# A change to a kernel

A Trainium2 kernel in Tile. Each change is traced through the code before it is run; then its result is given, and at the end why.

## The inputs

From the reference program:

~~~python
D_MODEL = 1024
BATCH = 1
SEQ = 2048
DEPTH = 1
DEC_BATCH = 1
DEC_SEQ = 2048
PAST_LEN = 128
HEAD_DIM = 64
A_HEADS = 8
A_KV_HEADS = 2
A_GROUP = A_HEADS // A_KV_HEADS
B_HEADS = 8
A_WIDTH = A_HEADS * HEAD_DIM
A_KV_WIDTH = A_KV_HEADS * HEAD_DIM
B_WIDTH = B_HEADS * HEAD_DIM
MIX_WIDTH = A_WIDTH + B_WIDTH
WINDOW = 128
A_BLOCK = 128
ROT_DIM = HEAD_DIM // 4
ROPE_THETA = 500000.0
GRID_W = 64
NA_ROWS_MAX = 8
NA_COLS = 16
NA_COL_BLOCK = 16
NA_KEY_COLS = 32
NA_N_COL_BLOCKS = GRID_W // NA_COL_BLOCK
PLE_DIM = 256
EPS = 1e-6
IN_WIDTHS = (A_WIDTH, A_KV_WIDTH, A_KV_WIDTH, A_WIDTH, B_WIDTH, B_WIDTH, B_WIDTH, B_WIDTH)
IN_WIDTH = sum(IN_WIDTHS)
IN_SPLITS = [int(v) for v in np.cumsum(IN_WIDTHS)[:-1]]
kernel_name = 'hymba_style_window_gqa_neighbourhood_encoder'
_drawn_inputs = setup_inputs
def setup_inputs(seed: int = 0) -> dict:
    key = jax.random.key(seed)
    ks = jax.random.split(key, 16)
    f32 = jnp.float32
    nrm = jax.random.normal
    return {
        'x_prompt': nrm(ks[0], (BATCH, SEQ, D_MODEL), f32),
        'x_sample': nrm(ks[1], (DEC_BATCH, DEC_SEQ, D_MODEL), f32),
        'p_prompt': nrm(ks[2], (DEPTH, BATCH, SEQ, PLE_DIM), f32),
        'p_sample': nrm(ks[3], (DEPTH, DEC_BATCH, DEC_SEQ, PLE_DIM), f32),
        'norm_w': 1.0 + 0.02 * nrm(ks[4], (DEPTH, D_MODEL), f32),
        'w_in': nrm(ks[5], (DEPTH, D_MODEL, IN_WIDTH), f32) * D_MODEL ** -0.5,
        'q_norm_a': 1.0 + 0.02 * nrm(ks[6], (DEPTH, HEAD_DIM), f32),
        'k_norm_a': 1.0 + 0.02 * nrm(ks[7], (DEPTH, HEAD_DIM), f32),
        'sink_a': 0.5 * nrm(ks[8], (DEPTH, A_HEADS), f32),
        'q_norm_b': 1.0 + 0.02 * nrm(ks[9], (DEPTH, HEAD_DIM), f32),
        'k_norm_b': 1.0 + 0.02 * nrm(ks[10], (DEPTH, HEAD_DIM), f32),
        'rpb_b': 0.1 * nrm(ks[11], (DEPTH, B_HEADS, 2 * NA_ROWS_MAX - 1, 2 * NA_COLS - 1), f32),
        'w_out': nrm(ks[12], (DEPTH, MIX_WIDTH, D_MODEL), f32) * MIX_WIDTH ** -0.5,
        'w_ple': nrm(ks[13], (DEPTH, PLE_DIM, D_MODEL), f32) * PLE_DIM ** -0.5,
        'w_ple_gate': nrm(ks[14], (DEPTH, D_MODEL, D_MODEL), f32) * D_MODEL ** -0.5,
    }
def setup_inputs(seed=0):
    import zlib
    import numpy as np
    out = dict(_drawn_inputs(seed))
    spreads = {}
    factors = {'norm_w': 8.0,
     'q_norm_a': 8.0,
     'k_norm_a': 8.0,
     'sink_a': 8.0,
     'q_norm_b': 8.0,
     'k_norm_b': 8.0,
     'rpb_b': 8.0,
     'p_prompt': 3.543,
     'p_sample': 3.551,
     'w_ple': 3.537,
     'w_ple_gate': 5.069}
    for name, (base, spread) in spreads.items():
        noise = np.random.default_rng([zlib.crc32(name.encode()), seed]).standard_normal(out[name].shape)
        drawn = base * np.exp(spread * noise) if base else spread * noise
        out[name] = jnp.asarray(drawn.astype(out[name].dtype))
    for name, factor in factors.items():
        out[name] = (out[name] * factor).astype(out[name].dtype)
    return out
~~~

## The kernel

This version passes the check below. Parts that the changes do not touch are left out, as marked.

~~~python
from contextlib import ExitStack
from functools import partial
from itertools import chain, islice
import numpy as np
import concourse.bass as bass
import concourse.tile as tile
from concourse import mybir
from concourse.masks import make_identity
F32 = mybir.dt.float32
F32R = mybir.dt.float32r
AF = mybir.ActivationFunctionType
ALU = mybir.AluOpType
AX = mybir.AxisListType
SEQ = 2048
DM = 1024
NT = SEQ // 128
KT = DM // 128
HD = 64
# ... lines 19 to 21 left out
COL_WIN = {0: (0, 24), 1: (8, 32), 2: (24, 32), 3: (40, 24)}
def window(b, cb):
    c0, nc_ = COL_WIN[cb]
    r0, wide, narrow = ROW_WIN[b]
    nr = wide if nc_ == 32 else narrow
    rows = 5 if nr == 15 else 4
    return r0, nr, c0, nc_, rows
# ... lines 29 to 32 left out
def query_rows(b, cb, j):
    r0, _, _, _, rows = window(b, cb)
    k0 = r0 + rows * j
    see = [r for r in range(8) if k0 - 7 <= min(max(8 * b + r - 4, 0), 24) <= k0 + rows - 1]
# ... lines 37 to 46 left out
PSB = {"pj": 3, "sc": 3, "ms": 2}
PSM = {"pt": "sc"}
SB = 5
KA = 33
PX = (14, 20)
PN = (6, 9)
PG = (3, 6)
PV = 21
PD = 9
PC = 6
PA = 4
PW = 13
PR = 14
PB = (26, 30)
TAIL = 8100
HOLD = {"wa": 20, "wb": 12, "wp": 0}
TW = 512
NU = SEQ // TW
AHEAD = 5
CP = 2
KB = 23
PLAN_A = (
    (0.04, 1, "sc", 0), (0.10, 1, "sc", 1), (0.12, 1, "sc", 2), (0.12, 1, "rest", 0), (0.14, 1, "sc", 3),
    (0.14, 1, "rest", 1), (0.14, 0, "po", 0),
    (0.22, 0, "po", 1), (0.34, 0, "po", 2), (0.36, 1, "den", 0), (0.45, 0, "fin", 0), (0.46, 1, "prep", 0),
    (0.75, 1, "pt", 0), (0.79, 1, "pt", 1), (0.88, 1, "pt", 2),
)
PLAN_B = (
    (0.00, 1, "sc", 0), (0.03, 1, "sc", 1), (0.07, 1, "sc", 2), (0.09, 0, "po", 2), (0.11, 1, "sc", 3), (0.16, 0, "po", 3),
    (0.16, 1, "exp", 0), (0.24, 0, "fin", 0), (0.35, 1, "prep", 0),
    (0.45, 1, "pt", 0), (0.52, 1, "pt", 1), (0.60, 1, "pt", 2), (0.66, 1, "po", 0), (0.74, 1, "pt", 3), (0.80, 1, "po", 1),
)
def emit(ctx, tc, io):
    nc = tc.nc
    dram = ctx.enter_context(tc.tile_pool(name="dram", bufs=1, space=bass.MemoryType.DRAM))
    cp = ctx.enter_context(tc.tile_pool(name="const", bufs=1))
    pp = ctx.enter_context(tc.tile_pool(name="psum", bufs=2, space=bass.MemoryType.PSUM))
    def ptile(shape, tag, name):
        tag = PSM.get(tag, tag)
        return pp.tile(shape, F32, tag=tag, name=name, bufs=PSB[tag])
    ident = cp.tile([128, 128], F32, tag="ident", name="ident")
    make_identity(nc, ident)
    rowwise = cp.tile([128, 128], F32, tag="rowwise", name="rowwise")
    nc.gpsimd.tensor_copy(rowwise.rearrange("p (r c) -> p r c", c=16), ident.rearrange("p (c r) -> p r c", r=8))
    nw = cp.tile([128, KT], F32, tag="nw", name="nw")
    nc.scalar.dma_start(nw, io["norm_w"])
    ms_a = cp.tile([128, 2 * NT], F32, tag="ms_a", name="ms_a")
    rs_b = cp.tile([128, 2 * NT], F32, tag="rs_b", name="rs_b")
    hr_b = cp.tile([128, 2 * NT], F32, tag="hr_b", name="hr_b")
# ... lines 96 to 99 left out
    nc.scalar.dma_start(wkt, io["qk_norms"])
# ... lines 101 to 105 left out
    main = ctx.enter_context(tc.tile_pool(name="main", bufs=1))
# ... lines 107 to 111 left out
    def rsqrt(v, y, n):
        nc.gpsimd.tensor_tensor(out=y, in0=v, in1=power.broadcast_to([128, n]), op=ALU.pow)
    copies = []
    def copied(src, rows, width):
        n = src.shape[1]
        d = dram.tile([rows, n], F32, tag=src.tensor.name + "_c", name=src.tensor.name + "_c")
        copies.extend((d[128 * j:128 * j + 128, c:c + width], src[128 * j:128 * j + 128, c:c + width])
                      for c in range(0, n, width) for j in range(rows // 128))
        return d
    def split_w(w, raw, sc, pin=lambda ins: ins):
        if sc is not None:
            pin(nc.scalar.activation(w[:, 0], raw, AF.Copy, scale=sc))
            pin(nc.vector.scalar_tensor_tensor(out=w[:, 1], in0=raw, scalar=sc, in1=w[:, 0].bitcast(F32),
                                               op0=ALU.mult, op1=ALU.subtract))
        else:
            pin(nc.scalar.copy(w[:, 0], raw))
            pin(nc.vector.tensor_tensor(out=w[:, 1], in0=raw, in1=w[:, 0].bitcast(F32), op=ALU.subtract))
# ... lines 129 to 140 left out
    def w_block(half, tag, j):
# ... lines 142 to 146 left out
        c0 = 1280 + 1024 * half + (512 if tag == "wb" else 0)
        return io["w_in"][128 * j:128 * j + 128, c0:c0 + 512]
    def load_w(half, tag):
        ws = []
        hold[0], step[0] = HOLD[tag], 4
        for j in range(KT):
# ... lines 153 to 155 left out
            else:
                raw = w[:, 1].bitcast(F32)
                nc.sync.dma_start(raw, plain_d[half, tag, j])
                jobs.append((f"{tag}{j}", partial(split_w, w, raw, nw[:, j:j + 1], P)))
            ws.append(w)
        return ws
    pre, due = [], []
    def presplit(load):
        if load:
# ... lines 165 to 167 left out
            if to_split:
# ... lines 169 to 171 left out
                due.append((to_split.pop(0), pre[0], 2 + pre[1] % 2))
                key, t, slot = due[0]
                nc.sync.dma_start(t[:, slot].bitcast(F32), w_block(*key))
        elif due:
            key, t, slot = due[0]
            raw, sc = t[:, slot].bitcast(F32), nw[:, key[2]:key[2] + 1]
            if key[0] in ("p", "o"):
                behind(nc.scalar.copy(t[:, 0], raw))
                behind(nc.vector.tensor_tensor(out=t[:, 1], in0=raw, in1=t[:, 0].bitcast(F32), op=ALU.subtract))
            else:
                behind(nc.scalar.activation(t[:, 0], raw, AF.Copy, scale=sc))
                behind(nc.vector.scalar_tensor_tensor(out=t[:, 1], in0=raw, scalar=sc, in1=t[:, 0].bitcast(F32),
                                                      op0=ALU.mult, op1=ALU.subtract))
# ... lines 185 to 188 left out
    def load_first(st, j, c, n):
        k = st.shape[1]
        nc.sync.dma_start(st[:, :, :n], io["w_in"][128 * j:128 * (j + k), c:c + n].rearrange("(j p) c -> p j c", p=128))
        return [st[:, i, :n] for i in range(k)]
    last_pe = []
    def pinned(ins):
        if last_pe:
            tc.add_manual_dep(ins.ins, last_pe.pop().name,
                              mybir.DependencyInfo(mybir.DependencyClass.NoSync, mybir.DependencyReason.DATA),
                              reason="tensor engine order")
        last_pe.append(ins.ins)
    def behind(ins):
        tc.add_manual_dep(ins.ins, last_pe[-1].name,
                          mybir.DependencyInfo(mybir.DependencyClass.NoSync, mybir.DependencyReason.DATA),
                          reason="behind the product")
    def mm(out, lhsT, rhs, start, stop):
        pinned(nc.tensor.matmul(out, lhsT, rhs, start=start, stop=stop))
    def tr(out, in_, eye=ident):
        pinned(nc.tensor.transpose(out, in_, eye))
    def project(ps, xr, w, cost):
        for k in range(KT):
# ... lines 210 to 223 stand in the diff
            yield
# ... lines 225 to 232 stand in the diff
            es = ap.tile([128, 4], F32, tag="es", name="es", bufs=3)
# ... lines 234 to 240 stand in the diff
        nc.gpsimd.tensor_tensor(out=g2, in0=gs.rearrange("p (h d) -> p h d", h=4),
                                in1=rd.unsqueeze(2).broadcast_to([128, 4, HD]), op=ALU.mult)
        sm["g2"] = g2.rearrange("p h d -> p (h d)")
        yield
    def split_q(pqt, q1, q2, part):
        a, z = 64 * part, 64 - 64 * part
        pin = P if part else lambda ins: ins
        pin(nc.scalar.copy(q1[part][a:a + 64], pqt[a:a + 64]))
        yield True
        pin(nc.vector.tensor_tensor(out=q2[part][a:a + 64], in0=pqt[a:a + 64], in1=q1[part][a:a + 64].bitcast(F32),
                                    op=ALU.subtract))
        nc.gpsimd.tensor_copy(q1[part][z:z + 64], q1[part][a:a + 64])
        yield True
    ab_stack = ctx.enter_context(ExitStack())
    ap = ab_stack.enter_context(tc.tile_pool(name="ab", bufs=1))
# ... lines 256 to 260 left out
    def load_block(key, tag, bufs):
        kind, f, i = key
        staged[key] = main.tile([128, 512], F32, tag=tag, name="st" + kind, bufs=bufs)
        if kind == "n":
            s, t = divmod(f, NT)
            src = io["x_n"][s][128 * t:128 * t + 128]
        else:
            src = io["x_a"][f] if f < 2 * NT else io["x_b"][f % (2 * NT)]
        nc.sync.dma_start(staged[key], src[:, 512 * i:512 * i + 512])
    def load_next():
        key = next(loads, None)
        if key is not None:
            load_block(key, "stage", 2)
    xt, stats = {}, {}
    def split(f, i, pin=lambda ins: ins, low=nc.gpsimd):
        if f >= 6 * NT:
            return
        if i == 0:
            xt[f] = main.tile([128, 2, KT, 128], F32R, tag="xr", name="xr", bufs=2)
        raw = staged.pop(("x", f, i)).rearrange("p (k t) -> p k t", k=4)
        hi, lo = (xt[f][:, a, 4 * i:4 * i + 4] for a in range(2))
        pin(nc.scalar.copy(hi, raw))
        low.tensor_tensor(out=lo, in0=raw, in1=hi.bitcast(F32), op=ALU.subtract)
        if f > 1:
            load_next()
    def square(f, i):
# ... lines 287 to 293 left out
        sqr = nc.scalar.activation(xn, xn, AF.Square, accum_out=ssq[:, 10 + i:11 + i])
# ... lines 295 to 303 left out
    warm = ap.tile([128, 512], F32R, tag="ot", name="warm", bufs=2)
    nc.vector.memset(warm.bitcast(F32), 0.0)
    ps = ptile([128, 512], "ms", "pwarm")
    for i in range(8):
        mm(ps, warm[:, :128], warm, True, True)
    wx = big([128, KT, 2, 256], F32R, "wx")
    w_q, w_g = ([main.tile([128, 2, 512], F32R, tag=f"{t}{j}", name=f"{t}{j}", bufs=1) for j in range(KT)]
                for t in ("wa", "wb"))
    st = [main.tile([128, 4, 256], F32, tag="p_t", name="ws", bufs=3) for _ in range(2)]
    raws_x, raws_q, raws_g = [], [], []
    for i in range(2):
        load_block(("x", 0, i), "stage", 2)
        raws_x += load_first(st[0][:, 2 * i:2 * i + 2], 2 * i, 0, 256)
    for i in range(2):
        raws_x += load_first(st[1][:, 2 * i:2 * i + 2], 4 + 2 * i, 0, 256)
    for i in range(2):
        load_block(("x", 1, i), "s", SB)
    raws_q += load_first(main.tile([128, 2, 512], F32, tag="p_t", name="ws", bufs=3), 0, 256, 512)
    raw = ap.tile([128, 4, 512], F32, tag="raw", name="ws", bufs=1)
    raws_q += load_first(raw[:, 0:2], 2, 256, 512)
    for i in range(2):
        load_block(("n", 0, i), "s", SB)
    raws_q += load_first(raw[:, 2:4], 4, 256, 512)
    cs = main.tile([128, 2, NT, 16], F32, tag="s", name="cs", bufs=SB)
    nc.sync.dma_start(cs, io["rope"])
    rw = ap.tile([128, 4, 16], F32, tag="rw", name="rw")
    nc.sync.dma_start(rw, io["rope_w"].partition_broadcast(128))
    for i in range(2):
        split(0, i, low=nc.vector)
# ... lines 333 to 340 left out
    raws_q += load_first(main.tile([128, 2, 512], F32, tag="p_t", name="ws", bufs=3), 6, 256, 512)
# ... lines 342 to 344 left out
        square(0, i)
    for i in range(2):
        square(1, i)
    blocks = [(half, tag, j) for half in range(2) for tag in ("wa", "wb") for j in range(KT)]
    parts_d = {(half, tag, j): dram.tile([128, 2, 512], F32, tag=f"sp_{half}{tag}{j}", name=f"sp_{half}{tag}{j}")
               for half, tag, j in blocks if half == 0 or tag == "wa" or j % 2 == 0}
    for half, tag, j in [("p", m, j) for m in range(2) for j in range(2)] + \
            [("o", name, j) for name in ("a11", "a12", "a22") for j in range(4)]:
        parts_d[half, tag, j] = dram.tile([128, 2, 512], F32, tag=f"sp_{half}{tag}{j}", name=f"sp_{half}{tag}{j}")
    to_split = list(parts_d)
    plain_d = {}
    for key in blocks:
        if key not in parts_d:
            plain_d[key] = dram.tile([128, 512], F32, tag="pl_%d%s%d" % key, name="pl_%d%s%d" % key)
            copies.append((plain_d[key], w_block(*key)))
# ... lines 360 to 366 stand in the diff
        nc.vector.tensor_tensor(out=tab[i // 2][:, i % 2], in0=cs[:, i % 2],
                                in1=rw[:, i].unsqueeze(1).broadcast_to([128, NT, 16]), op=ALU.mult)
    for j in (0, 2):
# ... lines 370 to 376 stand in the diff
    ks_a = big([128, 2, SEQ], F32R, "ks_a")
    vv = big([128, NT, 2, 2, HD], F32R, "vv")
    q2s = []
    for i in range(2):
        t = ap.tile([128, 2, 512], F32R, tag=f"q2{i}", name=f"q2{i}")
        nc.gpsimd.memset(t[64:128, 0].bitcast(F32), 0.0)
        nc.gpsimd.memset(t[0:64, 1].bitcast(F32), 0.0)
        q2s.append(t)
    ks_b, w_b, held = [], {}, {}
    v_d = {(half, s, cb): dram.tile([32, COL_WIN[cb][1], 4, 2, HD], F32, tag=f"v_d{half}{s}{cb}", name=f"v_d{half}{s}{cb}")
           for half in range(2) for s in range(2) for cb in range(4)}
    HS, HG, HN = {PX[0]: 0, PX[1]: 1}, {PG[0]: 0, PG[1]: 1}, {PN[0]: 0, PN[1]: 1}
    late = []
    last = {2 * NT - 2: 48, 4 * NT - 2: 24, 6 * NT - 2: 24}
    HX = {PB[0]: 0, PB[1]: 1}
    def keys_a(kt, t):
        pkt = ptile([128, 128], "ms", "pkt")
        tr(pkt, kt[:, 0:2, :].rearrange("p h d -> p (h d)"))
        c = slice(128 * t, 128 * t + 128)
        for e in range(2):
            a = 64 * e
            nc.scalar.activation(ks_a[a:a + 64, e, c], pkt[a:a + 64], AF.Copy, scale=wk[a:a + 64, 0:1])
        for e in range(2):
            a, z = 64 * e, 64 - 64 * e
            nc.vector.scalar_tensor_tensor(out=ks_a[z:z + 64, e, c], in0=pkt[a:a + 64], scalar=wk[a:a + 64, 0:1],
                                           in1=ks_a[a:a + 64, e, c].bitcast(F32), op0=ALU.mult, op1=ALU.subtract)
    def proj_a(f):
        s, t = divmod(f, NT)
        xr, ms, (ssq, ee) = xt.pop(f), ms_a[:, f:f + 1], stats.pop(f)
        ka = 22 if f in last else KA
        early = 1 < f < 2 * NT - 1
        pk = ptile([128, 256], "pj" if f > 1 else "sc", "pk")
# ... lines 409 to 412 left out
        P(nc.vector.tensor_scalar(out=ms, in0=ssq[:, 10:11], scalar1=ssq[:, 11:12], scalar2=1.0 / DM,
                                  op0=ALU.add, op1=ALU.mult))
        P(nc.vector.tensor_scalar(out=ee, in0=ms, scalar1=EPS, scalar2=EPS * EPS, op0=ALU.mult, op1=ALU.add))
        sq2 = ap.tile([128, 512], F32, tag="sq", name="sq2", bufs=2)
        nc.scalar.activation(sq2[:, :128], pk[:, 0:128], AF.Square)
        nc.vector.tensor_reduce(out=ssq[:, 8:10], in_=sq2[:, :128].rearrange("p (h d) -> p h d", d=HD),
                                op=ALU.add, axis=AX.X)
# ... lines 420 to 422 left out
        def values():
            P(nc.scalar.activation(vv[:, t, :, 0, :], pv, AF.Copy, scale=y[:, 10:11]))
            P(nc.vector.scalar_tensor_tensor(out=vv[:, t, :, 1, :], in0=pv, scalar=y[:, 10:11],
                                             in1=vv[:, t, :, 0, :].bitcast(F32), op0=ALU.mult, op1=ALU.subtract))
        def rope(v, n, tb):
            r = ap.tile([128, 2, 8, 16], F32, tag="vr_", name="r", bufs=2)
            cb_ = tab[tb][:, 0, t, :].unsqueeze(1).broadcast_to([128, n, 16])
            sb_ = tab[tb][:, 1, t, :].unsqueeze(1).broadcast_to([128, n, 16])
# ... lines 431 to 463 left out
        sq = ap.tile([128, 512], F32, tag="sq", name="sq", bufs=2)
# ... lines 465 to 475 left out
        pg = ptile([128, 512], "sc" if f == 1 else "pj", "pg")
# ... lines 477 to 490 left out
        gs = ap.tile([128, 512], F32, tag="qg", name="gs", bufs=6)
        nc.scalar.activation(gs, pg, AF.Tanh, scale=y[:, 11:12])
        def gate():
            P(nc.vector.scalar_tensor_tensor(out=gs, in0=gs, scalar=1.0, in1=pg, op0=ALU.add, op1=ALU.mult))
        if 1 < f < 2 * NT - 2:
            late.append(gate)
        else:
            gate()
        held[f] = q, gs, y
# ... lines 500 to 504 left out
    def combine():
        for i in range(2):
            for j in range(4):
                r = ap.tile([128, 2, 1024], F32, tag="raw", name="raw", bufs=1)
                w = io[("w_out", "w_gate")[i]]
# ... lines 510 to 513 left out
                for out, a, b, op in ((a22, a21, a22, ALU.add), (a21, a11, a21, ALU.subtract),
                                      (a11, a22, a11, ALU.subtract), (a12, a12, a11, ALU.subtract)):
# ... lines 516 to 521 left out
    def regroup(s):
        c = slice(NT * s, NT * s + NT)
        nc.sync.dma_start(ms_d[s * SEQ:(s + 1) * SEQ].rearrange("(t p) -> p t", p=128), ms_a[:, c])
        rows = ms_d.rearrange("(r k c) -> r k c", k=4, c=16)
        regroups.extend((ms_b[:, i:i + 1], rows[8 * (i // 4):8 * (i // 4) + 8, i % 4, :].rearrange("r c -> c r"))
                        for i in range(NT * s, NT * s + NT))
    regroups = []
    def regroup_next():
        for dst, src in regroups[:2]:
            P(nc.sync.dma_start(dst, src))
        del regroups[:2]
    def stats_b(s):
        c = slice(NT * s, NT * s + NT)
        tc.keep_in_program_order(nc.vector.tensor_scalar(out=ep_b[:, c], in0=ms_b[:, c], scalar1=EPS,
                                                         scalar2=EPS * EPS, op0=ALU.mult, op1=ALU.add))
        nc.vector.tensor_scalar(out=ms_b[:, c], in0=ms_b[:, c], scalar1=EPS, scalar2=None, op0=ALU.add)
        rsqrt(ms_b[:, c], rs_b[:, c], NT)
        nc.vector.tensor_scalar_mul(hr_b[:, c], rs_b[:, c], 0.5)
    qrest = {}
# ... lines 541 to 548 stand in the diff
        qrest[f] = split_q(pqt, q1, q2, 1)
        return q1, q2
# ... lines 551 to 599 stand in the diff
        return {"sc": sc, "pt": pt, "po": po, "fin": fin, "prep": lambda _: nxt(f) if kv else None,
                "den": lambda _: next(got["ex"]), "rest": lambda _: None if kv else next(qrest[f])}
    pending = []
    def keys_b(kt, b, cb):
        pkt = ptile([128, 2, 16, 8], "ms", "pktb")
        for i in range(2):
            tr(pkt[:, i].rearrange("p c r -> p (c r)"), kt[:, 2 * i:2 * i + 2, :].rearrange("p h d -> p (h d)"))
        for e in range(2):
            a, z = 64 * e, 64 - 64 * e
            hi, lo = (ks_b[e][p:p + 64, 8 * b:8 * b + 8, :, 16 * cb:16 * cb + 16].rearrange("p r i c -> p i c r")
                      for p in (a, z))
            nc.scalar.copy(hi, pkt[a:a + 64])
            nc.vector.tensor_tensor(out=lo, in0=pkt[a:a + 64], in1=hi.bitcast(F32), op=ALU.subtract)
    def proj_b(f):
        half, st = divmod(f - 2 * NT, 2 * NT)
        s, j = divmod(st, NT)
        b, cb = divmod(j, 4)
# ... lines 617 to 620 left out
        w_qk, w_vg = w_b[half]
        xr = xt.pop(f)
        pk = ptile([128, 512], "pj", "pqk")
        for i, c in enumerate(project(pk, xr, lambda k, b: ready("wa", k, w_qk)[:, b, :], 215)):
            at = i + 24 if f in last else i
            if i == PD and f == 2 * NT + 9:
                stats_b(1)
            if at in HX:
                split(f + 1, HX[at])
# ... lines 630 to 632 left out
        sq = ap.tile([128, 512], F32, tag="sq", name="sqb", bufs=2)
        nc.scalar.activation(sq, pk, AF.Square)
        ssq = ap.tile([128, 8], F32, tag="ssq", name="ssqb", bufs=3)
        nc.vector.tensor_reduce(out=ssq, in_=sq.rearrange("p (h d) -> p h d", d=HD), op=ALU.add, axis=AX.X)
        vr = ap.tile([128, 8], F32, tag="vr", name="vrb", bufs=2)
        y = ap.tile([128, 8], F32, tag="y", name="yb", bufs=4)
        nc.vector.tensor_scalar(out=vr, in0=ssq, scalar1=1.0 / HD, scalar2=ep_b[:, st:st + 1],
                                op0=ALU.mult, op1=ALU.add)
# ... lines 641 to 643 left out
        def normed():
            for dst, c in ((kt, 4), (qg[:, 0], 0)):
                behind(nc.vector.tensor_tensor(out=dst, in0=pk[:, 64 * c:64 * c + 256].rearrange("p (h d) -> p h d", d=HD),
                                               in1=y[:, c:c + 4].unsqueeze(2).broadcast_to([128, 4, HD]), op=ALU.mult))
        yield 0, False
        pv = ptile([128, 512], "pj", "pvg")
        for i, c in enumerate(project(pv, xr, lambda k, b: ready("wb", k, w_vg)[:, b, :], 215)):
            if i + 24 in HX and f not in last:
# ... lines 652 to 662 left out
        v = ap.tile([128, 4, 2, HD], F32R, tag="sq", name="vb", bufs=2)
        vp = pv[:, 0:256].rearrange("p (h d) -> p h d", d=HD)
# ... lines 665 to 667 left out
        for w, (c0, ncol) in COL_WIN.items():
            lo, hi = max(c0, 16 * cb), min(c0 + ncol, 16 * cb + 16)
            if lo < hi:
                nc.sync.dma_start(v_d[half, s, w][8 * b:8 * b + 8, lo - c0:hi - c0].rearrange("r c h a d -> c r (h a d)"),
                                  v[8 * (lo - 16 * cb):8 * (hi - 16 * cb)].bitcast(F32).rearrange("p h a d -> p (h a d)"))
        gs = qg[:, 1].rearrange("p h d -> p (h d)")
        nc.scalar.activation(gs, pv[:, 256:512], AF.Tanh, scale=hr_b[:, st:st + 1])
        nc.vector.scalar_tensor_tensor(out=gs, in0=gs, scalar=1.0, in1=pv[:, 256:512], op0=ALU.add, op1=ALU.mult)
        held[f] = qg[:, 0], gs
        for _ in range(2 if f % 8 == 4 else 1):
            if next(combining, 0) == 0:
                combined.append(f)
        yield 0, False
    def prep_b(f):
        q = held[f][0]
        pqt = ptile([128, 256], "ms", "pqtb")
        for i in range(2):
            tr(pqt[:, 128 * i:128 * i + 128], q[:, 2 * i:2 * i + 2, :].rearrange("p h d -> p (h d)"))
        q1 = ap.tile([128, 2, 256], F32R, tag="q1", name="q1b", bufs=3)
        q1, q2 = [q1[:, e] for e in range(2)], [q2s[f % 2][:, e, :256] for e in range(2)]
        for e in range(2):
            a, z = 64 * e, 64 - 64 * e
            nc.scalar.activation(q1[e][a:a + 64], pqt[a:a + 64], AF.Copy, scale=wk[a:a + 64, 1:2])
            nc.vector.scalar_tensor_tensor(out=q2[e][a:a + 64], in0=pqt[a:a + 64], scalar=wk[a:a + 64, 1:2],
                                           in1=q1[e][a:a + 64].bitcast(F32), op0=ALU.mult, op1=ALU.subtract)
# ... lines 693 to 695 left out
    def unit_b(f):
        half, st = divmod(f - 2 * NT, 2 * NT)
        s, j = divmod(st, NT)
        b, cb = divmod(j, 4)
        _, gs = held[f]
        r0, nr, c0, ncol, rows = window(b, cb)
        kc, nch = rows * ncol, nr // rows
        n = nr * ncol
        if cb != 2:
            off, _ = BIAS_OFF[(row_type(b), col_type(cb))]
            if not bt:
                bt.append(big([128, 2, 4, 512], F32, "bias"))
            bt.append(bt[0][:, len(bt) % 2])
            nc.sync.dma_start(bt[-1][:, :, :n], io["bias"][half][:, off:off + 4 * n].rearrange("p (h n) -> p h n", h=4))
        bias = bt[-1]
        vw = [ap.tile([128, 4, 2 * HD], F32R, tag=("vp", "vr_")[j % 2], name="vw", bufs=3 - j % 2) for j in range(nch)]
        for j in range(nch):
            nc.sync.dma_start(vw[j][:kc].bitcast(F32).rearrange("p h d -> p (h d)"),
                              v_d[half, s, cb][r0 + rows * j:r0 + rows * j + rows]
                              .rearrange("r c h a d -> (r c) (h a d)"))
        sees = [query_rows(b, cb, j) for j in range(nch)]
        order = sorted(range(nch), key=lambda j: sees[j][1] - sees[j][0])
        at = [16 * sum(z - a for a, z in sees[:j]) for j in range(nch + 1)]
        sm, p_ts, got = sm_tiles(), [], {}
        def sc(h):
            ps = ptile([128, 512], "sc", "scb")
            for j, q in enumerate(qs[f]):
                mm(ps[:, :n].rearrange("p (r c) -> p r c", c=ncol), q[h % 2][:, 128 * (h // 2):128 * (h // 2) + 128],
# ... lines 724 to 730 stand in the diff
            pt = ptile([128, 512], "pt", "ptb")
            for j in order:
                c = at[j] - 16 * sees[j][0]
                tr(pt[:kc, c:c + 128], sm["s"][h][:, kc * j:kc * j + kc], rowwise)
            p_t = main.tile([128, 2, 512], F32R, tag="p_t", name="p_t", bufs=3)
            hi, lo, pf = p_t[:kc, 0, :at[-1]], p_t[:kc, 1, :at[-1]], pt[:kc, :at[-1]]
            nc.scalar.copy(hi, pf)
            nc.vector.tensor_tensor(out=lo, in0=pf, in1=hi.bitcast(F32), op=ALU.subtract)
            p_ts.append(p_t)
        def po(x):
            h = (0, 2, 1, 3)[x]
            e, i = h % 2, h // 2
            if i == 0:
                got["po"] = ptile([128, 2, 256], "ms", "pob")
            if x == 0:
                got["ot"] = ap.tile([128, 2, 2, 128], F32, tag="ot", name="otb", bufs=2)
            po, ot = got["po"], got["ot"]
            for j in order[::-1]:
                a, z = sees[j]
                mm(po[:, i, :].rearrange("p (a q) -> p a q", a=2)[:, :, 16 * a:16 * z], vw[j][:kc, h, :],
                   p_ts[x][:kc, :, at[j]:at[j + 1]], j == order[-1], j == order[0])
            if i == 1:
                a, z = 64 * e, 64 - 64 * e
                pq = po.rearrange("p i (a q) -> p i a q", a=2)
                nc.scalar.copy(ot[a:a + 64], pq[z:z + 64])
                nc.vector.tensor_tensor(out=ot[a:a + 64], in0=pq[a:a + 64], in1=ot[a:a + 64], op=ALU.add)
        def fin(_):
            pgt = ptile([128, 2, 128], "sc", "pgtb")
            for i in range(2):
                tr(pgt[:, i, :], sm["g2"][:, 128 * i:128 * i + 128], rowwise)
            o_t = ap.tile([128, 2, 128], F32, tag="o_t", name="o_tb", bufs=2)
            nc.gpsimd.tensor_tensor(out=o_t, in0=got["ot"][:, :, 0], in1=got["ot"][:, :, 1], op=ALU.add)
            nc.vector.tensor_tensor(out=o_t, in0=pgt, in1=o_t, op=ALU.mult)
            nc.sync.dma_start(ob_d[s][b, :, 2 * half:2 * half + 2, cb, :], o_t)
        return {"sc": sc, "pt": pt, "po": po, "fin": fin, "prep": lambda _: nxt(f), "exp": lambda _: next(got["ex"])}
    tiles = [(s, u) for s in range(2) for u in range(NU)]
    x1_d = [dram.tile([128, KT, TW], F32, tag=f"x1_d{n}", name=f"x1_d{n}") for n in range(len(tiles))]
    ple_d = [dram.tile([128, KT, TW], F32, tag=f"ple_d{n}", name=f"ple_d{n}") for n in range(len(tiles))]
    p_st, p_rs, early = {}, {}, {}
    def load_p(n):
        if n < len(tiles):
            s, u = tiles[n]
            p_st[n] = []
            for k in range(2):
                st = main.tile([128, TW], F32, tag="stage", name="p32", bufs=2)
                nc.sync.dma_start(st, io["p_t"][s][128 * k:128 * k + 128, TW * u:TW * u + TW])
                p_st[n].append(st)
    def split_p(n, later=False):
        t = p_rs[n] = main.tile([128, 2, 2, TW], F32R, tag="xr", name="p_r", bufs=2)
        def job(hi, lo, src):
            nc.scalar.copy(hi, src)
            nc.vector.tensor_tensor(out=lo, in0=src, in1=hi.bitcast(F32), op=ALU.subtract)
        for k, src in enumerate(p_st.pop(n)):
            todo = partial(job, t[:, k, 0], t[:, k, 1], src)
            if later:
                jobs.append((f"p{n}", todo))
            else:
                todo()
    def load_early(name):
# ... lines 790 to 795 left out
        for tag, key in keys:
            w = main.tile([128, 2, 512], F32R, tag=tag, name=tag, bufs=1)
            nc.sync.dma_start(w.bitcast(F32), parts_d[key])
            early[name].append(w)
    def ple_ahead(n, tail=False):
        load_p(n + 1)
        for m in range(KT):
            ps = ptile([128, TW], "pj", "pple")
            if m == 5 and n + 1 < len(tiles):
                split_p(n + 1)
            flush("p0")
            for k in range(2):
                w, c = early["p"][2 * (m // 4) + k], 128 * (m % 4)
                for i, (a, b) in enumerate(((0, 0), (0, 1), (1, 0))):
                    mm(ps, w[:, a, c:c + 128], p_rs[n][:, k, b], k == 0 and i == 0, k == 1 and i == 2)
                    yield 215
# ... lines 812 to 818 stand in the diff
    def nxt(f):
        if f + 1 < 6 * NT:
            qs[f + 1] = prep_a(f + 1) if f + 1 < 2 * NT else prep_b(f + 1)
    def filler(f):
        gen = proj_a(f) if f < 2 * NT else proj_b(f)
        for n, (cost, last_one) in enumerate(gen):
            if last_one:
                next(gen)
            elif hold[0] > 0:
                hold[0] -= 1
            elif n % step[0] == step[0] - 1:
                pump()
            yield cost
    def drain(gen, count=10 ** 9):
        for _ in range(count):
            if next(gen, None) is None:
                return
    first = [filler(0), filler(1)]
    for count, w, raws in ((24, (), ()), (24, w_q, raws_q), (10 ** 9, w_g, raws_g)):
        if w is w_q:
            for j in range(KT // 2, KT):
                split_w(w[j], raws[j], nw[:, j:j + 1])
            drain(first[0], 23)
            for j in range(KT):
                split_w(w_g[j], raws_g[j], nw[:, j:j + 1], P)
            drain(first[0], 1)
            drain(first[1], 24)
            continue
        for gen in first:
            if count > 24 and gen is first[1]:
# ... lines 849 to 851 left out
    def paired(f, n):
        a, b = filler(f), filler(f + 1)
        half, w = (f - 2 * NT) // (2 * NT) + 1, []
        yield from islice(a, n)
        yield from islice(b, n)
        if half < 2:
            w.append(load_w(half, "wa"))
# ... lines 859 to 862 left out
        if half == 2:
# ... lines 864 to 867 left out
        if half < 2:
            w.append(load_w(half, "wb"))
# ... lines 870 to 876 left out
    done = 2
    prev = None
    owed = 0
    for f in range(6 * NT):
# ... lines 881 to 888 left out
        for kv in range(2 if in_a else 1):
            unit = unit_a(f, kv) if in_a else unit_b(f)
            for part, now, act, i in PLAN_A if in_a else PLAN_B:
                at = (kv + part) / (2 if in_a else 1)
# ... lines 893 to 913 left out
    with tc.tile_pool(name="c", bufs=1, reuse_waits="tile") as op:
# ... lines 915 to 970 left out
        pair = []
        def piece(m, k):
# ... lines 973 to 975 left out
            at = (4 * m + k) % 8
            if at in (3, 5):
                pair.append(main.tile([128, 2, 2, TW], F32R, tag="xr", name="opd", bufs=2))
# ... lines 979 to 993 left out
        def product(m, mi):
# ... lines 995 to 1000 left out
            ps, c = acc[key], 128 * mi
# ... lines 1002 to 1023 left out
        def result(n, i, mi, ps):
            stage, g = groups[n]
            h, t = ((0, 0), (0, 0), (1, 0), (1, 1), (1, 1), (1, 0), (0, 1))[i]
            first, final = i not in (1, 4, 5), i not in (0, 2, 3)
# ... lines 1028 to 1041 left out
            if not first:
                P(V.tensor_tensor(out=r, in0=ps, in1=r, op=ALU.add))
# ... lines 1044 to 1046 left out
            P(nc.scalar.activation(r, ps if first else r, AF.Tanh, scale=0.5))
            behind_tanh()
            ends.append((r, 2 * g + t, 4 * h + mi))
        ends = []
        def behind_tanh():
            if ends:
                r, n, m = ends.pop()
                P(nc.vector.scalar_tensor_tensor(out=r, in0=r, scalar=1.0, in1=loaded.pop(0), op0=ALU.add, op1=ALU.mult))
                P(nc.vector.scalar_tensor_tensor(out=r, in0=r, scalar=0.5, in1=loaded.pop(0), op0=ALU.mult, op1=ALU.add))
                load_x()
                load_x()
                s, u = divmod(n, 4)
                P(nc.sync.dma_start(io["y_t"][s].rearrange("(m p) t -> p m t", p=128)[:, m, TW * u:TW * u + TW], r))
# ... lines 1060 to 1067 left out
        rest = ple_ahead(AHEAD + 2, True)
        drain(rest, 24)
        for k in range(4):
            piece(0, k)
        load_q(0, "s2")
        drain(rest)
# ... lines 1074 to 1077 left out
        for m in range(7 * len(groups)):
            n, i = divmod(m, 7)
            if i >= 3:
                load_raw(n + 1, i - 3)
            if n == 0:
                flush({2: "0s2", 3: "0s1", 4: "0s3", 6: "0s4"}.get(i))
            for mi in range(4):
                if (n == 0 and i in (1, 2, 3, 5)) or (n == n_o - 1 and i >= 3) or (n == n_o and i < 3):
                    pump()
                combos(n, i, mi)
                for k in range(2 * mi, 2 * mi + 2) if mi < 2 else ():
                    piece(m + 1, k)
                result(n, i, mi, product(m, mi))
            if n == n_o - 1:
                load_q(1, STEPS[i])
            elif n == n_o and i < 3:
# ... lines 1094 to 1101 stand in the diff
    ang = np.arange(SEQ, dtype=np.float32)[:, None] * inv[None, :]
    c, s = np.cos(ang).astype(np.float32), np.sin(ang).astype(np.float32)
    t = np.stack([np.concatenate([c, c], 1), np.concatenate([-s, s], 1)])
    return np.ascontiguousarray(t.reshape(2, NT, 128, 16).transpose(2, 0, 1, 3))
def _bias_index():
    parts = []
    qr, qc = np.arange(128) % 8, np.arange(128) // 8
    for b in (0, 1, 3):
        for cb in (0, 1, 3):
            r0, nr, c0, ncol, _ = window(b, cb)
            r, c = (8 * b + qr)[:, None], (16 * cb + qc)[:, None]
            kr = np.repeat(r0 + np.arange(nr), ncol)[None, :]
            kc = np.tile(c0 + np.arange(ncol), nr)[None, :]
            rs, cs = np.clip(r - 4, 0, 24), np.clip(c - 8, 0, 48)
            ok = (kr >= rs) & (kr < rs + 8) & (kc >= cs) & (kc < cs + 16)
            idx = np.clip(kr - r + 7, 0, 14) * 31 + np.clip(kc - c + 15, 0, 30)
            parts.append((idx, ok))
    return parts
def kernel(x_prompt, x_sample, p_prompt, p_sample, norm_w, w_in, q_norm_a, k_norm_a, sink_a,
# ... lines 1121 to 1123 left out
    f = lambda a: np.ascontiguousarray(np.asarray(a))
    xs = [f(x_prompt)[0], f(x_sample)[0]]
    w_in = f(w_in)[0]
    x_all = np.stack(xs)
    x_a = x_all.reshape(2, NT, 128, KT, 128).transpose(0, 1, 4, 3, 2).reshape(2 * NT, 128, DM)
    x_b = x_all.reshape(2, 4, 8, 4, 16, KT, 128).transpose(0, 1, 3, 6, 5, 4, 2).reshape(2 * NT, 128, DM)
    x_r = x_all.reshape(2 * NU, TW, KT, 128).transpose(0, 3, 2, 1)
    qcols = np.concatenate([np.arange(64) + 64 * h for h in (0, 4, 1, 5, 2, 6, 3, 7)])
    cols = [np.arange(512, 768), qcols, np.arange(768, 1280)]
    cols += [np.arange(256) + 1280 + 512 * i + 256 * h for h in range(2) for i in range(4)]
    w_in = w_in[:, np.concatenate(cols)]
    qa, ka, qb, kb = (f(a)[0] for a in (q_norm_a, k_norm_a, q_norm_b, k_norm_b))
    qk_norms = np.stack([np.concatenate([a, a]) for a in (qa, ka, qb, kb)], 1)
    sw = lambda a: np.concatenate([a[8:16], a[0:8]])
    rope_w = np.stack([qa[:16], sw(qa), ka[:16], sw(ka)])
    rpb = f(rpb_b)[0].reshape(8, 15 * 31)
    bias = []
    for half in range(2):
        cols = []
        for idx, ok in _bias_index():
            for h in range(4 * half, 4 * half + 4):
                cols.append(np.where(ok, rpb[h][idx], np.float32(NEG)))
        bias.append(np.concatenate(cols, 1))
    arrays = {
        "x_a": f(x_a), "x_b": f(x_b), "x_n": x_all, "x_r": f(x_r),
        "p_t": f(np.stack([f(p_prompt)[0, 0].T, f(p_sample)[0, 0].T])),
        "norm_w": f(f(norm_w)[0].reshape(KT, 128).T), "w_in": f(w_in),
        "qk_norms": f(qk_norms), "rope_w": f(rope_w), "sink": f(sink_a)[0], "bias": f(np.stack(bias)),
# ... lines 1152 to 1155 left out
    io = {n: nc.dram_tensor(n, a.shape, mybir.dt.from_np(a.dtype), kind="ExternalInput").ap() for n, a in arrays.items()}
    io["y_t"] = nc.dram_tensor("y_t", (2, DM, SEQ), F32, kind="ExternalOutput").ap()
# ... lines 1158 to 1162 left out
~~~

## The check

Each version is built for the chip and then run in the instruction-level simulator with its race detector on. The run must end, and the outputs must be finite and agree with the reference within bounds. A version can fail by a data race, a semaphore race, a deadlock, NaN or inf, wrong values, a read of memory that it has not written, or a refusal by the build. The simulator fills memory that was never written with NaN and refuses most reads of bytes that still belong to an earlier tile. Tile gives a tile its slot at its first write; tiles of one tag take their slots in the order in which the code first writes them, while other ready work may be reordered; a deadlock over slots is found when the kernel is built.

## Change 1, to the kernel above

~~~diff
--- before.py
+++ after.py
@@ -210,14 +210,15 @@
             for i, (a, b) in enumerate(((0, 0), (0, 1), (1, 0))):
                 mm(ps, xr[:, a, k, :], w(k, b), k == 0 and i == 0, k == KT - 1 and i == 2)
                 yield cost, k == KT - 1 and i == 2
-    def softmax(i, ps, n, bias, sm):
-        s = main.tile([128, 512], F32, tag="s", name="s", bufs=SB)
-        nc.vector.tensor_tensor_reduce(out=s[:, :n], in0=ps[:, :n], in1=bias, scale=1.0, scalar=-3.0e38,
+    def softmax(i, ps, n, bias, sm, s=None):
+        if s is None:
+            s = main.tile([128, 512], F32, tag="s", name="s", bufs=SB)[:, :n]
+        nc.vector.tensor_tensor_reduce(out=s, in0=ps[:, :n], in1=bias, scale=1.0, scalar=-3.0e38,
                                        op0=ALU.add, op1=ALU.max, accum_out=sm["mx"][:, i:i + 1])
         sm["s"].append(s)
     def sm_tiles():
         return {"s": [], **{k: ap.tile([128, 4], F32, tag=k, name=k, bufs=3) for k in ("mx", "nm", "den", "rd")}}
-    def exps(sm, n, fct, gs, sink=None):
+    def exps(sm, fct, gs, sink=None):
         mx, nm, den, rd, ss = (sm[k] for k in ("mx", "nm", "den", "rd", "s"))
         if sink is None:
             nc.vector.tensor_scalar_mul(nm, mx, -1.0)
@@ -225,8 +226,7 @@
         else:
             nc.vector.scalar_tensor_tensor(out=nm, in0=mx, scalar=-1.0, in1=sink[1], op0=ALU.mult, op1=ALU.min)
         for n_, i in enumerate((0, 2, 1, 3) if sink is None else range(4)):
-            ex = nc.scalar.activation(ss[i][:, :n], ss[i][:, :n], AF.Exp, bias=nm[:, i:i + 1],
-                                      accum_out=den[:, i:i + 1])
+            ex = nc.scalar.activation(ss[i], ss[i], AF.Exp, bias=nm[:, i:i + 1], accum_out=den[:, i:i + 1])
             if sink is None and n_ == 0:
                 P(ex)
         if sink is not None:
@@ -234,7 +234,12 @@
             nc.vector.tensor_tensor(out=es, in0=sink[0], in1=nm, op=ALU.add)
             nc.scalar.activation(es, es, AF.Exp)
             yield
-            nc.vector.tensor_tensor(out=den, in0=den, in1=es, op=ALU.add)
+            for half in range(2):
+                for e in range(2):
+                    rows = slice(64 * e, 64 * e + 64)
+                    nc.vector.tensor_tensor(out=rd[64 * half:64 * half + 64, e::2], in0=den[rows, half::2],
+                                            in1=es[rows, half::2], op=ALU.add)
+            den = rd
         nc.vector.reciprocal(out=rd, in_=den)
         nc.vector.tensor_scalar_mul(rd, rd, fct)
         g2 = ap.tile([128, 4, HD], F32, tag="g2", name="g2", bufs=2)
@@ -360,7 +365,12 @@
     sums = [dram.tile([4, 128, 4, 512], F32, tag=f"sums{i}", name=f"sums{i}") for i in range(2)]
     w_gate_c = copied(io["w_gate"], DM, 1024)
     snk = ap.tile([128, 2, 8], F32, tag="snk", name="snk")
-    nc.sync.dma_start(snk[:, 0, :], io["sink"].partition_broadcast(128))
+    snk_all = ap.tile([128, 8], F32, tag="snk_all", name="snk_all")
+    nc.sync.dma_start(snk_all, io["sink"].partition_broadcast(128))
+    for e in range(2):
+        rows = slice(64 * e, 64 * e + 64)
+        nc.vector.tensor_copy(snk[rows, 0].rearrange("p (a b) -> p a b", b=2),
+                              snk_all[rows, e::2].unsqueeze(2).broadcast_to([64, 4, 2]))
     nc.vector.tensor_scalar_mul(snk[:, 1, :], snk[:, 0, :], -1.0)
     tab = [ap.tile([128, 2, NT, 16], F32, tag="vp", name=f"tab{i}", bufs=3) for i in range(2)]
     for i in range(4):
@@ -370,7 +380,7 @@
         raws_g += load_first(main.tile([128, 2, 512], F32, tag="p_t", name="ws", bufs=3), j, 768, 512)
     for j in range(4, KT):
         raws_g += load_first(ap.tile([128, 1, 512], F32, tag="qg", name="wg", bufs=6), j, 768, 512)
-    mask = ap.tile([128, 384], F32, tag="vp", name="mask", bufs=3)
+    mask = ap.tile([128, 320], F32, tag="vp", name="mask", bufs=3)
     nc.sync.dma_start(mask, io["band"])
     load_next()
     load_next()
@@ -541,8 +551,10 @@
     def prep_a(f):
         q = held[f][0]
         pqt = ptile([128, 512], "ms", "pqt")
+        halves = pqt.rearrange("p (r x e q) -> p r e x q", r=2, x=2, e=2)
         for i in range(4):
-            tr(pqt[:, 128 * i:128 * i + 128], q[:, 2 * i:2 * i + 2, :].rearrange("p h d -> p (h d)"))
+            tr(halves[:, i // 2, i % 2], q[:, 2 * i:2 * i + 2, :].rearrange("p h d -> p (h d)"),
+               ident.rearrange("p (x q) -> p x q", x=2))
         q1 = [ap.tile([128, 512], F32R, tag="q1", name="q1", bufs=3) for _ in range(2)]
         q2 = [q2s[f % 2][:, e] for e in range(2)]
         drain(split_q(pqt, q1, q2, 0))
@@ -551,49 +563,75 @@
     def unit_a(f, kv):
         s, t = divmod(f, NT)
         _, gs, y = held[f]
-        k0, k1 = max(0, t - 1), min(NT, t + 2)
-        n = 128 * (k1 - k0)
-        m0 = 128 * (k0 - t + 1)
-        sm, prs, got = sm_tiles(), [], {}
+        left, right = t > 0, t < NT - 1
+        span = [(0 if left else 128 - 64 * half, 320 if right else 256 - 64 * half) for half in range(2)]
+        sm, pairs, prs, got = sm_tiles(), [], [], {}
         def sc(i):
+            pair, half = divmod(i, 2)
+            a, z = span[half]
+            c0, n = 128 * t - 128 + 64 * half, z - a
+            if half == 0:
+                pairs.append(ap.tile([128, 640], F32, tag="ev", name="s2", bufs=3))
+                if not right:
+                    nc.gpsimd.memset(pairs[pair][:, 256:320], 0.0)
             ps = ptile([128, 512], "sc", "sc")
             for j, q in enumerate(qs[f]):
-                mm(ps[:, :n], q[kv][:, 128 * i:128 * i + 128], ks_a[:, kv, 128 * k0:128 * k1], j == 0, j == 1)
-            softmax(i, ps, n, mask[:, m0:m0 + n], sm)
+                mm(ps[:, :n], q[kv][:, 128 * i:128 * i + 128], ks_a[:, kv, c0 + a:c0 + z], j == 0, j == 1)
+            softmax(i, ps, n, mask[:, a:z], sm, pairs[pair][:, 320 * half + a:320 * half + z])
             if i == 3:
-                got["ex"] = exps(sm, n, y[:, 11:12], gs[:, 256 * kv:256 * kv + 256],
+                got["ex"] = exps(sm, y[:, 11:12], gs[:, 256 * kv:256 * kv + 256],
                                  (snk[:, 0, 4 * kv:4 * kv + 4], snk[:, 1, 4 * kv:4 * kv + 4]))
                 next(got["ex"])
         def pt(j):
-            if j >= k1 - k0:
-                return
-            pt = ptile([128, 4, 128], "pt", "pt")
-            for i in range(4):
-                tr(pt[:, i, :], sm["s"][i][:, 128 * j:128 * j + 128])
+            pt = ptile([128, 512], "pt", "pt")
+            r, c = slice(0, 128), slice(0, 512)
+            if j < 2:
+                if j == 1:
+                    c = slice(0 if left else 256, 512 if right else 256)
+                for x in range(c.start // 128, c.stop // 128):
+                    half, pair = divmod(x, 2)
+                    col = (128, 384)[half] if j == 0 else (0, 512)[half]
+                    tr(pt[:, 128 * x:128 * x + 128], pairs[pair][:, col:col + 128])
+            else:
+                r, c = slice(0 if right else 64, 128 if left else 64), slice(0, 256)
+                for pair in range(2):
+                    tr(pt[:r.stop, 128 * pair:128 * pair + 128], pairs[pair][:, 256:256 + r.stop])
             pr = main.tile([128, 2, 512], F32R, tag="p_t", name="pr", bufs=3)
-            pf = pt.rearrange("p h q -> p (h q)")
-            nc.scalar.copy(pr[:, 0], pf)
-            nc.vector.tensor_tensor(out=pr[:, 1], in0=pf, in1=pr[:, 0].bitcast(F32), op=ALU.subtract)
+            nc.scalar.copy(pr[r, 0, c], pt[r, c])
+            nc.vector.tensor_tensor(out=pr[r, 1, c], in0=pt[r, c], in1=pr[r, 0, c].bitcast(F32), op=ALU.subtract)
             prs.append(pr)
         def po(j):
             if j == 0:
                 got["po"] = ptile([128, 512], "ms", "po")
-            if j < k1 - k0:
-                v = vv[:, k0 + j, kv].rearrange("p a d -> p (a d)")
-                for i in range(2):
-                    mm(got["po"], v, prs[j][:, i], j == 0 and i == 0, k0 + j == k1 - 1 and i == 1)
+            def part(i, d, rows, cols, at):
+                mm(got["po"][:, at:at + cols.stop - cols.start], vv[rows, t + d, kv].rearrange("p a d -> p (a d)"),
+                   prs[j][rows, i, cols], j == 0 and i == 0, j == 2 and i == 1)
+            for i in range(2):
+                if j == 0:
+                    part(i, 0, slice(0, 128), slice(0, 512), 0)
+                elif j == 1:
+                    if left:
+                        part(i, -1, slice(0, 128), slice(0, 256), 0)
+                    if right:
+                        part(i, 1, slice(0, 128), slice(256, 512), 256)
+                else:
+                    if right:
+                        part(i, 1, slice(0, 64), slice(0, 256), 0)
+                    if left:
+                        part(i, -1, slice(64, 128), slice(0, 256), 256)
         def fin(_):
             pgt = ptile([128, 2, 128], "sc", "pgt")
             for i in range(2):
                 tr(pgt[:, i, :], sm["g2"][:, 128 * i:128 * i + 128])
             ot = ap.tile([128, 2, 128], F32, tag="ot", name="ot", bufs=2)
-            ph2 = got["po"].rearrange("p (i e q) -> p e i q", e=2, q=128)
+            ph2 = got["po"].rearrange("p (x i e q) -> p e x i q", x=2, i=2, e=2)
+            oh = ot.rearrange("p i (x q) -> p x i q", x=2)
             for e in range(2):
                 a, z = 64 * e, 64 - 64 * e
-                nc.scalar.copy(ot[a:a + 64], ph2[z:z + 64, e])
+                nc.scalar.copy(oh[a:a + 64], ph2[z:z + 64, e])
             for e in range(2):
                 a = 64 * e
-                nc.vector.tensor_tensor(out=ot[a:a + 64], in0=ph2[a:a + 64, e], in1=ot[a:a + 64], op=ALU.add)
+                nc.vector.tensor_tensor(out=oh[a:a + 64], in0=ph2[a:a + 64, e], in1=oh[a:a + 64], op=ALU.add)
             nc.vector.tensor_tensor(out=ot, in0=pgt, in1=ot, op=ALU.mult)
             nc.sync.dma_start(oa_d[s].rearrange("(i p) q -> p i q", p=128)[:, 2 * kv:2 * kv + 2, 128 * t:128 * t + 128],
                               ot)
@@ -724,7 +762,7 @@
                    ks_b[h % 2][:, r0:r0 + nr, h // 2, c0:c0 + ncol], j == 0, j == 1)
             softmax(h, ps, n, bias[:, h, :n], sm)
             if h == 3:
-                got["ex"] = exps(sm, n, hr_b[:, st:st + 1], gs)
+                got["ex"] = exps(sm, hr_b[:, st:st + 1], gs)
                 next(got["ex"])
         def pt(x):
             h = (0, 2, 1, 3)[x]
@@ -812,7 +850,7 @@
             if tail:
                 ev = main.tile([128, TW], F32, tag="s", name="ev", bufs=SB)
             else:
-                ev = ap.tile([128, TW], F32, tag=("ev", "sq")[m // 2 % 2], name="ev", bufs=2)
+                ev = ap.tile([128, TW], F32, tag=("ev", "sq")[m // 2 % 2], name="ev", bufs=3 - m // 2 % 2)
             P(nc.scalar.copy(ev, ps))
             nc.sync.dma_start(ple_d[n][:, m], ev)
     qs = {}
@@ -1094,8 +1132,8 @@
                 flush("1" + STEPS[i + 4])
         behind_tanh()
 def _band():
-    q = np.arange(128)[:, None]
-    k = np.arange(384)[None, :]
+    q = np.arange(128)[:, None] % 64
+    k = np.arange(320)[None, :]
     return np.where((k >= q) & (k <= q + 256), 0.0, NEG).astype(np.float32)
 def _rope():
     inv = np.power(500000.0, -np.arange(0, 16, 2, dtype=np.float64) / 16).astype(np.float32)
~~~

### Trace

1. The hunks, in order.
- `softmax`: accepts a destination `s`; the default is the tag "s" tile cut to `[:, :n]`.
- `exps`: drops `n`; the sink add writes `rd` from `den`, `es` with partition halves exchanged.
- `snk`: new tile `snk_all` [128, 8], two VectorE copies into `snk[rows, 0]`.
- `mask`: 384 to 320 columns, tag "vp".
- `prep_a`: transposes write a strided view `halves` of `pqt`, with a 3-D view of `ident`.
- `unit_a`: scores go to `pairs` [128, 640], tag "ev", bufs 3; `pt`, `po`, `fin` are re-indexed.
- `unit_b`: call of `exps`.
- `ple_ahead`: tag "ev" gets bufs 3, "sq" stays 2.
- `_band`: rows modulo 64, 320 columns.

2. `softmax` in phase B. `sm["s"][h]` is now n wide. `pt` reads columns up to `kc * nch = rows * ncol * (nr // rows) <= n`, inside the view.

3. `prep_a` layout. The column is r·256 + x·128 + e·64 + q. Transpose i writes `halves[:, i // 2, i % 2]`, shape [128, 2, 64], x step 128. Token x·64 + q lands at r·256 + x·128 + e·64 + q; `ident` viewed as (x q) is still contiguous. i = 0 covers columns 0-63 and 128-191, i = 1 covers 64-127 and 192-255, i = 2 and 3 the same plus 256: all 512 are written, in one bank. By `qcols`, transpose i holds head i on partitions 0-63 and head i+4 on 64-127. Score block i (pair = i // 2, half = i % 2) thus has rows e·64 + q, head 2·pair + e, token half·64 + q. The Trainium skill, page "PSUM — Partial Sum Buffer", warns of misplaced stepped outputs for transposes of 1- or 2-byte elements; these are fp32. Phase B already drives matmuls with 3-D PSUM outputs; the transpose builder's own shape test is not among the printed lines.

4. Scores. Column j of a half maps to key 128t − 128 + 64·half + j. Key minus query is j − 128 − q, so the window is q <= j <= q + 256, which is `_band` with q = row % 64.
- t = 0: spans (128, 320), (64, 320); keys 0:192 and, with c0 = −64, 0:256.
- t = 7: spans (0, 320); keys 768:1088, 832:1152.
- t = 15: spans (0, 256), (0, 192); keys 1792:2048, 1856:2048.
The highest key lies in tile t+1 at most, as before.

5. Does `pt` read unwritten columns of `pairs`?
- j = 0 reads 128:256 (half 0, tile t) and 384:512 (half 1, j 64:192, keys 128t onward). At t = 0 half 0 wrote 128:320 and half 1 wrote 384:640; at t = 15 they wrote 0:256 and 320:512. Covered.
- j = 1 reads 0:128 (tile t−1) only if `left`, and 512:640 (tile t+1) only if `right`.
- j = 2 reads 256:256 + r.stop. At t = 0, r = 0:64, columns 256:320, written by half 0. In the middle 256:384 holds keys 0-63 of tile t+1 (half 0), then keys 64-127 of tile t−1 (half 1). At t = 15, r = 64:128 and the transpose reads 256:384; 256:320 is filled by `nc.gpsimd.memset(pairs[pair][:, 256:320], 0.0)`, an SBUF target.
The copies read `pt[r, c]`, always within what the transposes wrote. Exp acts in place on `ss[i]`, views of the same tile.

6. `po` accumulation. j = 0, i = 0 has `start=True` over all 128 partitions and 512 columns; every later matmul has `start=False` and adds. j = 1 adds tile t−1 into 0:256 (half 0) and tile t+1 into 256:512 (half 1), matching `pr[:, :, c]`. j = 2 adds `vv[0:64, t+1]` into half 0 and `vv[64:128, t−1]` into half 1, reading only rows `r` of `pr`. Each half then has 320 keys, none twice. `stop` is set on both i = 1 matmuls of j = 2; by the same PSUM page the last flag has no effect on hardware.

7. Row tiles at j = 2. For 0 < t < 15 the TensorE stream is: rows 0:64 into columns 0:256, rows 64:128 into 256:512, rows 0:64, rows 64:128. All four write the single tile `got["po"]`, [128, 512] fp32, one bank, on all four quadrants. The Trainium skill, page "TensorE: Matmul & The Clock Gate", says the operands' start partition picks the row tile and that such matmuls run concurrently. The PSUM page says different row tiles may not access one bank at the same time, that software must synchronise them, and that disjoint columns do not help. What orders them? `mm` calls `pinned`, which adds a `DependencyClass.NoSync` edge: queue order, no wait. Tile gives two TensorE writes into one tile queue order only. No semaphore stands between the two row tiles, so this is a PSUM bank conflict, first at t = 1, kv = 0. At t = 0 only rows 0:64 run, behind a full 128-row matmul.

8. Sink. For e = 0, `snk_all[0:64, 0::2]` is heads 0, 2, 4, 6, each doubled. Column 4·kv + 2·pair + half thus holds head 4·kv + 2·pair + e, matching step 3. Both row halves are written before `tensor_scalar_mul` fills `snk[:, 1]`.

9. Denominator. `rd[64·half + q, e::2]` receives `den[64e + q, half::2]`: column 2·pair + e gets block 2·pair + half, rows e. That is token order by head, as `g2` needs. Four writes cover `rd`. Both inputs start on partition 64e; only the output shifts, as in `keys_a`. The in-place `reciprocal` overlaps exactly.

10. `fin`. `po` columns are half·256 + pair·128 + e·64 + q, which is "(x i e q)". `ph2[.., e]` is [64, x, i, q], equal to `oh`. Values land where `pgt` expects them.

11. Slots of "ev". A unit writes two `pairs`; three slots exist. The next unit's `sc` 0 takes the third; its `sc` 2 needs the slot of the earlier pair 0, last read at that unit's ("pt", 2) at 0.88, ahead of 0.12 of the following period on TensorE. No cycle appears. Both users declare bufs 3 (3 − 0; "sq" gives 3 − 1 = 2). Growth is 3·2560 − 2·2048 = 3584 bytes plus `snk_all`; the total cannot be formed, since `big` is left out.

12. Weighing. Layouts, coverage and slots close. The open fault is step 7, present in every interior tile regardless of schedule. A refusal at build for space or for the 3-D transpose would come earlier, but no printed line shows one. The expected outcome is a bank conflict on `got["po"]` between row tiles, reported as a race.

Verdict before the run: it fails with a data race (chance of passing: 36 in 100).

### Result

The version failed with a data race.

~~~text
PsumBankConflict: PSUM bank conflict (core 0): PE WRITE(po_1117) and the earlier PE WRITE(po_1117) both use PSUM bank 1, partitions 0-31, and nothing orders them: the earlier instruction is PE instruction #382 and engine PE is only synchronized with PE instructions through #359. PSUM collision: two Tensor Engine matmuls from different row tiles (stationary operands at SBUF partitions 0 and 64, tiling mode 64x128) write the same PSUM bank quadrant (partitions 0-127 and 0-127) without ordering. The PE array runs different row tiles of one tiling mode concurrently; on trn2 this is NRT error 1004 (PSUM_COLLISION) at 4 or more fp32 columns per matmul and silently wrong sums at 1-2 columns.
Prior Instruction I-1136 :  PE Matmult out=[dt.float32@po_1117_set:[[512, 128], [1, 256]]] in=[dt.float32r@pr_1058_set:[[1024, 64], [1, 256]], dt.float32r@vv_283_set+512:[[4096, 64], [1, 128]]] start_tensor_calc=False stop_tensor_calc=False tile_size=(64, 128) tile_position=(0, 0) 
Current Instruction I-1137 :  PE Matmult out=[dt.float32@po_1117_set+256:[[512, 128], [1, 256]]] in=[dt.float32r@pr_1058_set+65536:[[1024, 64], [1, 256]], dt.float32r@vv_283_set+262144:[[4096, 64], [1, 128]]] start_tensor_calc=False stop_tensor_calc=False tile_size=(64, 128) tile_position=(64, 0) 
~~~

## Trying a fix

Step 7 found this fault. The message's I-1136 is its rows 0:64 matmul into columns 0:256 of po_1117, and I-1137 its rows 64:128 matmul into columns 256:512, at tile positions (0, 0) and (64, 0), with only the queue order of `pinned` between them.

~~~diff
--- before.py
+++ after.py
@@ -598,6 +598,12 @@
                     tr(pt[:r.stop, 128 * pair:128 * pair + 128], pairs[pair][:, 256:256 + r.stop])
             pr = main.tile([128, 2, 512], F32R, tag="p_t", name="pr", bufs=3)
-            nc.scalar.copy(pr[r, 0, c], pt[r, c])
-            nc.vector.tensor_tensor(out=pr[r, 1, c], in0=pt[r, c], in1=pr[r, 0, c].bitcast(F32), op=ALU.subtract)
+            moves = [(r, c)]
+            if j == 2 and left and right:
+                nc.gpsimd.memset(pr[0:64, :, 256:512].bitcast(F32), 0.0)
+                moves = [(slice(0, 64), c), (slice(64, 128), slice(256, 512))]
+            for rows, to in moves:
+                nc.scalar.copy(pr[rows, 0, to], pt[rows, c])
+                nc.vector.tensor_tensor(out=pr[rows, 1, to], in0=pt[rows, c], in1=pr[rows, 0, to].bitcast(F32),
+                                        op=ALU.subtract)
             prs.append(pr)
         def po(j):
@@ -619,5 +625,7 @@
                         part(i, 1, slice(0, 64), slice(0, 256), 0)
                     if left:
-                        part(i, -1, slice(64, 128), slice(0, 256), 256)
+                        rows, cols = ((slice(0, 128), slice(256, 512)) if right else
+                                      (slice(64, 128), slice(0, 256)))
+                        part(i, -1, rows, cols, 256)
         def fin(_):
             pgt = ptile([128, 2, 128], "sc", "pgt")
~~~

In interior tiles the left product now spans all 128 rows, with zeros against the 64 unwanted keys, so no interior unit mixes row tiles 0 and 64. A full-height product beside a 64-row one in this bank already passed at t = 0. The zeros use free columns of `pr`, so space is unchanged. The risks are the extra partial writes to `pr`, the bank's reuse between t = 14 and t = 15, and a fault that the early stop hid in later tiles or in phase B. Chance of passing: 77 in 100.

The patched version stopped with an error in the simulator.

~~~text
RuntimeError: I-1142: start=False matmul into po_1120 outside an open accumulation group in that PSUM bank (none started, already stopped, or the data belongs to another group): missing start=True?
~~~

### A second try, on top of the first

The first fault is gone, and another that it hid now shows. The patch adds three instructions ahead of these products, a memset, a copy and a subtract, so I-1136 and I-1137 become likely I-1139 and I-1140, and I-1142 the left product of the second pass, i = 1. `part` passes `j == 2 and i == 1` as stop. In an interior tile the right product, at columns 0:256, therefore closes the accumulation group, and the left product, at 256:512 of the same tile `po`, follows with `start=False` and no open group. Step 6 relied on the last flag having no effect on hardware, but the check follows the group by bank. At t = 0 there is no left product, so nothing follows the stop. The change's stop expression is the cause. One repair is to stop once, on the last product issued.

~~~diff
--- before.py
+++ after.py
@@ -612,5 +612,5 @@
             def part(i, d, rows, cols, at):
                 mm(got["po"][:, at:at + cols.stop - cols.start], vv[rows, t + d, kv].rearrange("p a d -> p (a d)"),
-                   prs[j][rows, i, cols], j == 0 and i == 0, j == 2 and i == 1)
+                   prs[j][rows, i, cols], j == 0 and i == 0, j == 2 and i == 1 and (at == 256 or not left))
             for i in range(2):
                 if j == 0:
~~~

The stop now falls on the left product at column 256 wherever there is one, and on the right product only at t = 0, which is the last in each case. Stopping on part of the bank already passed at t = 0, where only columns 0:256 carried it. No instruction or byte is added. What stays open is a row-tile pair across units at t = 15, or a later fault in values or slots that the early stops hid. Chance of passing: 83 in 100.

The patched version passed the check.

The run confirms both repairs, though it was not made on a chip: in interior tiles no two row tiles of one mode write `po`, and the group stops once, on its last product. The first try cures the conflict that a chip would meet. The second try only moves the stop flag, which has no effect on hardware, so it satisfies the check and changes nothing that a chip would do. Together they add a memset and two partial writes to `pr`, and the left product of an interior tile is full-height again. The 320-column scores stay. No other printed line needs the same mending.

## Why change 1 failed

The deciding rule comes from the Trainium skill, page "PSUM — Partial Sum Buffer": different row tiles of one tiling mode may not write one bank × quadrant unsynchronised, even in disjoint columns. Before the change, the `po` of `unit_a` used full 128-row operands, all in one row tile.

The second fault falls under the check's own rule: a `start=False` matmul without `skip_group_check=True` needs an accumulation group that is still open in its bank, so among such matmuls only the last product of the group may carry the stop flag. Step 6 is right that on hardware the flag has no effect; this fault is one of the check.

A chip would be harmed by the first: at 256 columns per matmul, error 1004.

The trace in hindsight. Step 7 decided the first fault. Step 6 noted the stop on both i = 1 matmuls of j = 2 and set it against the hardware; the check is stricter, and it stopped the first try there.

Step 3 rested on the unprinted shape test of the transpose builder, step 11 on the unprinted `big`. The build went through, which settles both: the 3-D transpose output was accepted, the space sufficed, and the three "ev" slots gave no deadlock. The failing version stopped at the conflict, so its values were not run to the end. The indexing of steps 3, 4, 8, 9 and 10 stands unchanged in the patched version, whose outputs agreed with the reference.

The offsets in the first message confirm t = 1, kv = 0 from step 7. A partition of `vv` holds 4096 elements, 256 per tile and 128 per kv, so `+512` is tile 2 = t + 1 at kv = 0, and `+262144` = 64·4096 is partition 64 of tile 0 = t − 1.

To carry over. When a change slices matmul operands to start at different partitions (here 0:64 and 64:128), check whether those matmuls are different row tiles of one tiling mode and write the same PSUM bank and quadrant; queue order and disjoint columns do not separate row tiles, while a completion wait or an explicit drain, separate banks or full-height operands padded with zeros do. For the check, see too that, among matmuls without `skip_group_check=True`, the stop flag sits only on the last matmul of the group.
